# A change to a kernel

A Trainium2 kernel in raw Bass. Each change is traced through the code before it is run; then its result is given, and at the end why.

## The inputs

From the reference program:

~~~python
D_MODEL = 1024
BATCH = 1
SEQ = 512
DEPTH = 2
N_MEM = 256
HEAD_DIM = 64
ROPE_DIM = HEAD_DIM // 4
ROPE_THETA = 500000.0
RMS_EPS = 1e-6
N_TOK_HEADS = 12
N_MEM_HEADS = 4
MIX_WIDTH = (N_TOK_HEADS + N_MEM_HEADS) * HEAD_DIM
MEM_Q = N_MEM_HEADS * HEAD_DIM
D_FF = ((8 * D_MODEL // 3 + 255) // 256) * 256
Q_BLOCK = 128
DSA_KV_RANK = 128
DSA_NOPE = HEAD_DIM - ROPE_DIM
IDX_HEADS = 8
IDX_DIM = 64
DSA_TOPK_MAX = 256
DSA_COLS = [N_TOK_HEADS * HEAD_DIM, DSA_KV_RANK, ROPE_DIM,
            IDX_HEADS * IDX_DIM, IDX_DIM, IDX_HEADS, MEM_Q]
NSA_GROUPS = 2
NSA_HPG = N_TOK_HEADS // NSA_GROUPS
CMP_LEN = 32
CMP_STRIDE = 16
CMP_HIDDEN = 128
SLC_LEN = 64
SLC_TOP_MAX = 16
WIN = 512
NSA_Q_BLOCK = 64
FORCE_SCORE = 1e9
NSA_KV = NSA_GROUPS * HEAD_DIM
NSA_COLS = [N_TOK_HEADS * HEAD_DIM, NSA_KV, NSA_KV, NSA_KV, NSA_KV, NSA_KV, NSA_KV,
            N_TOK_HEADS * 3, MEM_Q]
N_A = (DEPTH + 1) // 2
N_B = DEPTH // 2
N_MIXERS = 2
N_GLA_LAYERS = (DEPTH + 1) // 2
def setup_inputs(seed=0):
    out = dict(first_inputs(seed))
    for name, value in second_inputs(seed + 1).items():
        if name != "x":
            out[name + "_2"] = value
    return out
def setup_inputs(seed=0):
    import zlib
    import numpy as np
    out = dict(_drawn_inputs(seed))
    spreads = {}
    factors = {'mem_norm': 8.0,
     'dsa_ckv_norm': 4.453,
     'nsa_cmp_pos_k': 64.0,
     'gla_b_gate_up_2': 8.0,
     'swa_sinks_2': 8.0,
     'ffn_norm': 3.913,
     'nsa_cmp_pos_v': 5.606,
     'nsa_cmp_k_w1': 4.038,
     'nsa_cmp_k_w2': 3.84}
    for name, (base, spread) in spreads.items():
        noise = np.random.default_rng([zlib.crc32(name.encode()), seed]).standard_normal(out[name].shape)
        drawn = base * np.exp(spread * noise) if base else spread * noise
        out[name] = __import__('jax').numpy.asarray(drawn.astype(out[name].dtype))
    for name, factor in factors.items():
        out[name] = (out[name] * factor).astype(out[name].dtype)
    return out
~~~

## The kernel

This version passes the check below. Parts that the changes do not touch are left out, as marked.

~~~python
from collections import namedtuple
from contextlib import ExitStack
import numpy as np
import concourse.bass as bass
from concourse import mybir
F32 = mybir.dt.float32
F32R = mybir.dt.float32r
BF16 = mybir.dt.bfloat16
I32 = mybir.dt.int32
ALU = mybir.AluOpType
ACT = mybir.ActivationFunctionType
AX = mybir.AxisListType
P = 128
SEQ, D, N_MEM, DEPTH = 512, 1024, 256, 2
KT = D // P
TT = SEQ // P
HD, ROPE = 64, 16
# ... lines 18 to 20 left out
FT = D_FF // P
HALF_FT = D_FF2 // P // 2
N_CMP = (SEQ - 32) // 16 + 1
CMP_PAIRS = 16
GLA_HEADS, GLA_CHUNK = 4, 64
N_CHUNK = SEQ // GLA_CHUNK
# ... lines 27 to 31 left out
RING = 4
RAW = 2
AHEAD = RING - 1
# ... lines 35 to 45 left out
def plan():
    jobs = [("kx", 1)] + [(f"qidx{j}", 1) for j in range(4)] + [("widxT", 0), ("ckv", 1), ("mk0.0", 1), ("ckvsum", 0), ("qmem0.0", 1)]
# ... lines 48 to 62 left out
    for stage, h in GLA_STAGES:
        jobs += {"gate": [(f"gg{h}", 1)], "keys": [(f"gket{h}", 0), (f"gatt{h}", 0)],
                 "turn": [(f"got{h}.{j}", 0) for j in range(2)]}.get(stage, [])
    for l in range(DEPTH):
        if l == 1:
# ... lines 68 to 80 stand in the diff
OWN = {f"{prefix}.{j}": 2 + j % 4 for prefix in ("cat0", "cat1", "scat") for j in range(KT)}
# ... lines 82 to 88 stand in the diff
NARROW = {"gates": 3 * TOK_HEADS, "glr": 16}
_chunks = _small = 0
for _name, _c in JOBS:
    CHUNK[_name], SMALL[_name] = _chunks, _small
    if _name not in OWN:
        JOB[_name] = len(JOB)
# ... lines 95 to 97 left out
INVERSES = [name for name, _ in JOBS if "inv" in name]
INVERSES.remove("meminv")
INVERSES[0:0] = ["inv.attn0", "inv.mem"]
for _late in ["inv.ffn0", "inv.attn1", "inv.ffn1", "inv.mixpre0", "inv.x"]:
    INVERSES.insert(INVERSES.index("inv.mixpost0"), _late)
INVERSES.insert(INVERSES.index("inv.mixpost1"), "inv.mixpre1")
# ... lines 104 to 109 stand in the diff
RESTS_BY_POOL = KT // 2
SCALED_BANK = {0: 6, 2: 7, 3: 6, 5: 4, 6: 5, 7: 7}
STAYING = [5, 6, 7]
# ... lines 113 to 116 left out
FIRST = {
         "mlppre0": "mup00.0", "mixpre1": "sk", "mlppre1": "mup10.0"}
SUMS = ["attn0", "mem", "ffn0", "attn1", "ffn1", "final", "mixpost0", "mlppre0", "mlppost0",
        "mixpre1", "mixpost1", "mlppre1", "mlppost1"]
SUMMED = ["mixpost0", "mlppost0", "mixpost1", "mlppost1"]
# ... lines 122 to 147 left out
SWA_START = [sum(P * len(key_tiles("swa", before)) for before in range(qt)) for qt in range(TT + 1)]
# ... lines 149 to 152 left out
def program(nc, A):
    with ExitStack() as ctx:
        def sb(name, shape, dt=F32, where=ctx):
            return where.enter_context(nc.sbuf_tensor(name, shape, dt))
        def sem(name):
            return ctx.enter_context(nc.semaphore(name))
# ... lines 159 to 166 left out
            k_dsa = [sb(f"k_dsa_{part}", [P, SEQ], F32R, s) for part in ("hi", "lo")]
# ... lines 168 to 197 left out
            k_nsa = [sb(f"k_nsa_{part}", [P, 4, SEQ], F32R, s) for part in ("hi", "lo")]
# ... lines 199 to 228 left out
            gla_hi = sb("gla_hi", [P, KT, SEQ], F32R, s)
# ... lines 230 to 247 left out
            gla_lo = sb("gla_lo", [P, KT, SEQ], F32R, s)
        with ExitStack() as s:
            sq_q = sb("sq_q", [P, KT, SEQ], where=s)
            sk = sb("sk", [P, SEQ], where=s)
            sv = sb("sv", [P, TT, 2, HD + 1], where=s)
            k_swa = [sb(f"k_swa_{part}", [P, 2, SEQ], F32R, s) for part in ("hi", "lo")]
# ... lines 254 to 262 left out
            mact_hi = sb("mact_hi", [P, HALF_FT, SEQ], F32R, s)
            mact_lo = sb("mact_lo", [P, HALF_FT, SEQ], F32R, s)
# ... lines 265 to 267 left out
            h_hi = sb("h_hi", [P, KT, SEQ], F32R, s)
            h_lo = sb("h_lo", [P, KT, SEQ], F32R, s)
# ... lines 270 to 273 left out
        tmp = sb("tmp", [P, 2, SEQ])
        sq = sb("sq", [P, 2, SEQ])
        sqacc = sb("sqacc", [P, SEQ])
# ... lines 277 to 281 left out
        ident = sb("ident", [P, P])
# ... lines 283 to 288 left out
        ones = sb("ones", [P, P])
        eps = sb("eps", [P, 1])
# ... lines 291 to 302 left out
        eps_out = sb("eps_out", [P, TT])
        both_halves = sb("both_halves", [P, NARROW["gates"]])
        root, inv_root = rinv[:, 0:TT], oscale[:, 0:TT]
# ... lines 306 to 309 left out
        bank = [ctx.enter_context(nc.psum_tensor(f"bank{b}", [P, SEQ], F32)) for b in range(8)]
# ... lines 311 to 342 left out
        def x_bank(k):
            return bank[2 + k][:, :]
        def scaled_bank(k):
# ... lines 346 to 351 stand in the diff
            else:
                eng.wait_ge(x_added, len(ADDED_BY_VECTOR) * b + ADDED_BY_VECTOR.index(k) + 1)
# ... lines 354 to 358 left out
        chunks_used = sem("chunks_used")
        small_done = sem("small_done")
        evacuated = [sem(f"evacuated{b}") for b in range(2)]
        consts_made = sem("consts_made")
        sq_done, sq_added = sem("sq_done"), sem("sq_added")
# ... lines 364 to 366 left out
        inverse_ready, root_ready = sem("inverse_ready"), sem("root_ready")
# ... lines 368 to 371 left out
        eps_made, halves_made = sem("eps_made"), sem("halves_made")
        gain_rounded, gain_split = sem("gain_rounded"), [sem("gain_split_even"), sem("gain_split_odd")]
        gained_sq_done, gained_sq_added = sem("gained_sq_done"), sem("gained_sq_added")
        x_normed, m_scaled = sem("x_normed"), sem("m_scaled")
# ... lines 376 to 381 stand in the diff
        dsa_masked = sem("dsa_masked")
        q1_scaled, mem_q_scaled = sem("q1_scaled"), sem("mem_q_scaled")
        cmp_scored, cmp_reduced, cmp_shifted, cmp_weighed = (sem("cmp_" + n) for n in ("scored", "reduced", "shifted", "weighed"))
        cmp_turned, cmp_moved, cmp_valued, cmp_inverted, cmp_out = (sem("cmp_" + n) for n in ("turned", "moved", "valued", "inverted", "out"))
# ... lines 386 to 410 left out
        def col(name, k=0):
            n = GAINS.index(name) * KT + k if name in GAINS else len(GAINS) * KT + EXTRA.index(name)
            return cols[:, n:n + 1]
        def wait_evacuated(eng, name, later=0):
            n = JOB[name]
            eng.wait_ge(evacuated[n % 2], n // 2 + 1 + later)
        def wait_product(eng, name, later=0):
            chunks = dict(JOBS)[name]
            if chunks:
                eng.wait_ge(chunks_used, CHUNK[name] + chunks + later)
            else:
                eng.wait_ge(small_done, SMALL[name] + 1)
        def of(name):
            return bank[OWN[name] if name in OWN else JOB[name] % 2]
# ... lines 425 to 493 left out
        def _(pool):
# ... lines 495 to 541 left out
            def shift_sink(head):
                pool.wait_ge(max_ready, UNIT0["swa"] + TT * (head + 1))
                if head >= 2:
                    pool.wait_ge(sink_ready, head - 1)
                nc.gpsimd.tensor_tensor(of_head(sink_shift, head), of_head(nmax, head), sinks[:, head:head + 1].to_broadcast([P, TT]),
# ... lines 547 to 566 stand in the diff
                return start
            def index_scores(qt, between):
# ... lines 569 to 626 left out
        def _(pe):
            def bank_free(n, per=0, i=0):
                if per or n >= 2:
                    pe.wait_ge(evacuated[n % 2], n // 2 + per // 2 * i)
            def chunk_ready(t, per=0, i=0):
                pe.wait_ge(lo_ready, t + 1 + per * i)
            def three(out, w, xs, first, last, swap=False):
                (wh, wl), (xh, xl) = w, xs
                for n, (a, b) in enumerate(((wh, xh), (wh, xl), (wl, xh))):
                    if swap:
                        a, b = b, a
                    r = nc.tensor.matmul(out, a, b, start=first and n == 0, stop=last and n == 2)
                return r
# ... lines 640 to 666 stand in the diff
                    r = rest(k)
# ... lines 668 to 675 stand in the diff
            def add_scaled(post, k):
                pe.wait_ge(m_scaled, KT * SUMMED.index(post) + LAST_ORDER.index(k) + 1)
                nc.tensor.matmul(x_bank(k), ident[:, :], tmp[:, k % 2, :], start=False, stop=True).then_inc(x_summed, 1)
            def after_norm(out, t, xs, norm):
                for k in range(KT):
                    wh, wl = slot(t, k)
# ... lines 682 to 688 left out
            def slot(t, k, width=P):
                return (w_hi[:, t % RING, k * P:k * P + width], w_lo[:, t % RING, k * P:k * P + width])
# ... lines 691 to 770 left out
            def rounded(name, k):
                pe.wait_ge(gain_rounded, KT * GAINED.index(name) + k + 1)
# ... lines 773 to 1028 left out
            def up(prefix, tiles, norm):
                n0, t0 = JOB[f"{prefix}.0"], CHUNK[f"{prefix}.0"]
                def products(u, i=0):
                    bank_free(n0 + u, 4, i)
                    chunk_ready(t0 + u, 4, i)
                    out = bank[(n0 + u) % 2][:, :]
                    for k in range(KT):
# ... lines 1036 to 1042 stand in the diff
                    for u in range(4):
                        products(u, i)
            def up_late(prefix, tiles, norm):
                n0, t0 = JOB[f"{prefix}.0"], CHUNK[f"{prefix}.0"]
# ... lines 1047 to 1059 left out
                products(second, 1, range(KT // 2, KT)).then_inc(chunks_used, 1)
                for u in range(2, 4):
                    products(tile(u), u, range(KT)).then_inc(chunks_used, 1)
# ... lines 1063 to 1072 stand in the diff
                            chunk_ready(t, step * per_tile, i)
                            ks_ = min(KT, tiles - c * KT)
                            for k in range(ks_):
                                f = c * KT + k
                                if j == 0:
# ... lines 1078 to 1083 stand in the diff
            def memory_keys(l, j):
                pe.wait_ge(mem_rest if l else mem_split, KT)
# ... lines 1086 to 1182 left out
                    column_tile("ks", norm="attn1")
# ... lines 1184 to 1353 left out
            for stage, h in GLA_STAGES:
# ... lines 1355 to 1365 left out
                    gla_outputs(h)
                elif stage == "turn":
# ... lines 1368 to 1374 stand in the diff
                        if k == 6:
                            sum_late("mixpre1")
                        r = three(of("sq0")[:, :], slot(t, k), (h_hi[:, k, :], h_lo[:, k, :]), k == 0, k == KT - 1)
                    r.then_inc(chunks_used, 1)
# ... lines 1379 to 1405 left out
                        swa_scores(1, qt)
# ... lines 1407 to 1421 stand in the diff
                    begin_sum(k + 1)
                add_scaled("mlppost1", k)
        @block.scalar
        def _(act):
# ... lines 1426 to 1431 left out
            def split_ahead(t):
                while following[0] <= min(t + AHEAD, N_CHUNKS - 1):
                    split(following[0])
                    following[0] += 1
            def product(name, c=None):
                n = dict(JOBS)[name]
                if n:
                    split_ahead(CHUNK[name] + n - 1)
                wait_product(act, name)
# ... lines 1441 to 1443 left out
            def square(k, name, src, n=SEQ, **how):
                b = 9 * SUMS.index(name)
                if b or k >= 2:
                    act.wait_ge(sq_added, b + k if k >= 2 else b)
                nc.scalar.activation(square_of(name, k, n), src, ACT.Square, **how).then_inc(sq_done, 1)
# ... lines 1449 to 1459 stand in the diff
                rounded(1)
                gain(0)
                rounded(2)
                gain(1)
                rounded(3)
                rounded(4)
                gain(2)
                rounded(5)
                gain(3)
                rounded(6)
                rounded(7)
                for n, k in enumerate(STAYING):
                    act.wait_ge(post_split[0], (KT - RESTS_BY_POOL) * b + k - RESTS_BY_POOL + 1)
                    nc.scalar.activation(x[:, k, :], added_tile(k), ACT.Copy).then_inc(x_moved, 1)
                act.wait_ge(x_moved, len(STAYING) * (b + 1))
# ... lines 1475 to 1594 left out
            def loop(t0, steps, per, body):
                split_ahead(t0 - 1)
                over = t0 + per * steps + AHEAD > N_CHUNKS
                with act.Fori(0, steps - over) as i:
                    body(i, lambda u: split(t0 + u + AHEAD, per, i))
                following[0] = t0 + per * (steps - over) + AHEAD
                if over:
                    last = steps - 1
                    body(last, lambda u: split_ahead(t0 + per * last + u))
# ... lines 1604 to 1615 left out
            def up_relu(l, half):
                t0, n0 = CHUNK[f"mup{l}{half}.0"], JOB[f"mup{l}{half}.0"]
                c0 = 2 * FT + HALF_FT * (2 * l + half)
                def body(i, ahead):
                    for f in range(4):
                        ahead(f)
                        act.wait_ge(chunks_used, t0 + f + 1 + 4 * i)
                        act.wait_ge(act_made, c0 + f - 1 + 4 * i)
                        nc.scalar.activation(sq[:, f % 2, :], bank[(n0 + f) % 2][:, :], ACT.Relu).then_inc(relu_done, 1)
# ... lines 1625 to 1631 stand in the diff
                        for c in range(per_tile):
                            ahead(j * per_tile + c)
                        act.wait_ge(evacuated[(n0 + j) % 2], (n0 + j) // 2 + 1 + step // 2 * i)
                        act.wait_ge(sq_added, 9 * SUMS.index(name) + j + step * i)
                        tile = src[:, bass.ds(step * i + j, 1), :].rearrange("p a n -> p (a n)")
                        if name in ("attn1", "final"):
                            scale = gains_at(name, j + step * i) if name == "attn1" else both_gains[:, bass.ds(j + step * i, 1)]
                            nc.scalar.activation(h_hi[:, bass.ds(step * i + j, 1), :].rearrange("p a n -> p (a n)"), tile, ACT.Identity,
                                                 scale=scale).then_inc(gain_rounded, 1)
                        nc.scalar.activation(sq[:, j % 2, :], tile, ACT.Square).then_inc(sq_done, 1)
                        if name == "final":
# ... lines 1643 to 1649 stand in the diff
            for k in range(1, KT, 2):
                act.dma_start(x[:, k, :], A["xT"][:, k, :]).then_inc(x_in[k], 16)
# ... lines 1652 to 1908 left out
            for l in range(DEPTH):
# ... lines 1910 to 1936 left out
                call(ACT.Sqrt)
                for j in range(KT - 1):
# ... lines 1939 to 1959 stand in the diff
                        act.wait_ge(x_moved, len(STAYING) * len(FOLLOWED) + k + 1)
# ... lines 1961 to 1963 left out
        def _(dve):
# ... lines 1965 to 1971 left out
            def add_square(k, name, n=SEQ, per=0, i=0):
                b = SUMS.index(name)
                dve.wait_ge(sq_done, KT * b + k + 1 + per * i)
                dve.wait_ge(sq_added, 9 * b + k + 1 + per * i)
                acc = sum_tile(name)[:, 0:n]
                nc.vector.tensor_tensor(acc, acc, square_of(name, k, n), ALU.add).then_inc(sq_added, 1)
            def last_square_apart(name):
                dve.wait_ge(sq_added, 9 * SUMS.index(name) + KT)
                dve.sem_inc(sq_added, 1)
            def roots_on_diagonal(job, n=SEQ):
                a = n // P
                wait_evacuated(dve, job)
                nc.vector.reciprocal(inv_root[:, 0:a], root[:, 0:a]).then_inc(inverse_ready, 1)
# ... lines 1985 to 2197 left out
            def up_relu(l, half):
                n0, t0 = JOB[f"mup{l}{half}.0"], CHUNK[f"mup{l}{half}.0"]
                c0, r0 = 2 * FT + HALF_FT * (2 * l + half), HALF_FT * (2 * l + half)
                with dve.Fori(0, HALF_FT // 4) as i:
                    for f in range(4):
# ... lines 2203 to 2209 left out
                        nc.vector.tensor_tensor(mact_lo[:, j, :].rearrange("p a n -> p (a n)"), tmp[:, f % 2, :],
                                                mact_hi[:, j, :].rearrange("p a n -> p (a n)").bitcast(F32), ALU.subtract).then_inc(act_ready, 1)
            def down(prefix, per_tile, step_, name, dst, add):
                n0, t0 = JOB[f"{prefix}.0"], CHUNK[f"{prefix}.0"]
                zero_sum(name)
                if name == "final":
# ... lines 2216 to 2221 stand in the diff
                        ins = nc.vector.tensor_tensor(d, d, b, ALU.add) if add else nc.vector.tensor_copy(d, b)
                        ins.then_inc(evacuated[(n0 + j) % 2], 1)
                        if name in ("attn1", "final"):
# ... lines 2225 to 2227 left out
                            hi, lo = (part[:, bass.ds(step_ * i + j, 1), :].rearrange("p a n -> p (a n)") for part in (h_hi, h_lo))
# ... lines 2229 to 2486 left out
            for l in range(DEPTH):
                if l == 1:
# ... lines 2489 to 2523 left out
                    for head in range(-1, SWA_HEADS):
# ... lines 2525 to 2534 left out
                        elif head in (0, 1):
                            rest_of_queries("swa", last - 1, sq_q[:, last - 1, :], [head])
                        elif head in (2, 3):
# ... lines 2538 to 2578 stand in the diff
                                                       ALU.mult, ALU.subtract).then_inc(post_split[0], 1)
                def add_normed_last(name):
                    rstd = inverse(f"sum.{name}")
                    b = SUMMED.index(name)
                    for k in LAST_ORDER:
                        if k < BY_PE:
                            to = tmp[:, k % 2, :]
                            if k >= 2:
                                dve.wait_ge(x_summed, k - 1)
                        else:
                            to = gained[:, k - BY_PE, :] if k < KT - 1 else scaled_bank(k)
                        nc.vector.scalar_tensor_tensor(to, m[:, k, :], col(name, k), rstd, ALU.mult, ALU.mult).then_inc(m_scaled, 1)
# ... lines 2591 to 2597 stand in the diff
                        wait_product(dve, f"sum.mlppre{l}")
                        step(nc.vector.tensor_scalar(mean_sq[:, :], of(f"sum.mlppre{l}")[:, 0:TT], EPS, None, ALU.add))
# ... lines 2600 to 2606 stand in the diff
    k, n = w.shape
    pad = -n % P
# ... lines 2609 to 2655 left out
        for half in range(2):
# ... lines 2657 to 2660 left out
    inv = 500000.0 ** (-np.arange(0, ROPE, 2, dtype=np.float64) / ROPE)
# ... lines 2662 to 2664 left out
    half = ROPE // 2
# ... lines 2666 to 2683 left out
        for name, src in (("attn", "attn_norm"), ("ffn", "ffn_norm"), ("mem", "mem_norm"), ("mixpre", "ln_mix_pre_2"),
                          ("mixpost", "ln_mix_post_2"), ("mlppre", "ln_mlp_pre_2"), ("mlppost", "ln_mlp_post_2")):
# ... lines 2686 to 2707 left out
def build(nc, arrays):
    A = {n[3:]: nc.dram_tensor(n, a.shape, mybir.dt.from_np(a.dtype), kind="ExternalInput").ap() for n, a in arrays.items()}
    A["out"] = nc.dram_tensor("out", (KT, P, SEQ), F32, kind="ExternalOutput").ap()
# ... lines 2711 to 2719 left out
~~~

## The check

Each version is built for the chip and then run in the instruction-level simulator with its race detector on. The run must end, and the outputs must be finite and agree with the reference within bounds. A version can fail by a data race, a semaphore race, a deadlock, NaN or inf, wrong values, a read of memory that it has not written, or a refusal by the build. The simulator fills memory that was never written with NaN and refuses most reads of bytes that still belong to an earlier tile.

## Change 1, to the kernel above

~~~diff
--- before.py
+++ after.py
@@ -68,13 +68,13 @@
             jobs += [("sk", 1), ("sv", 1), ("sq0", 1), ("svT", 0)] + [(f"sq{j}", 1) for j in range(1, KT)]
             jobs += [(f"scat.{j}", 0) for j in range(KT)]
         jobs += [(f"mix{l}.{j}", 1) for j in range(KT)]
-        jobs += [(f"sum.mixpost{l}", 0)]
+        jobs += [(f"sum.mixpost{l}", 0), (f"sum.mixpost{l}.b", 0)]
         for half in range(2):
             jobs += [(f"mup{l}{half}.{j}", 1) for j in range(HALF_FT)]
             if half:
                 jobs += [(f"sum.mlppre{l}", 0)]
             jobs += [(f"mdown{l}{half}.{j}", 2) for j in range(KT)]
-        jobs += [(f"sum.mlppost{l}", 0)]
+        jobs += [(f"sum.mlppost{l}", 0)] + ([] if l else [(f"sum.mlppost{l}.b", 0)])
     return [j for job in jobs for j in ([job, (inverse_of(job[0]), 0)] if job[0].startswith("sum.") and
                                         "mlppre" not in job[0] else [job])]
 JOBS = plan()
@@ -82,7 +82,8 @@
 OWN["sq0"] = 2
 OWN["sq1"] = 3
 OWN.update({f"sum.mlppre{l}": 3 for l in range(DEPTH)})
-OWN.update({f"inv.{name}": 2 for name in ("mixpost0", "mlppost0", "mixpost1")})
+for _name in ("mixpost0", "mlppost0", "mixpost1"):
+    OWN.update({f"sum.{_name}": 3, f"sum.{_name}.b": 3, f"inv.{_name}": 2, f"inv.{_name}.b": 3})
 OWN.update({f"got{h}.1": 5 for h in range(4)}, gatt0=5)
 OWN.update({f"q0.{j}": 2 + j for j in range(6)}, dsa_k=2, dsa_v=3)
 JOB, CHUNK, SMALL = {}, {}, {}
@@ -104,6 +105,9 @@
 GAINED = ["attn0", "ffn0", "attn1", "ffn1", "mixpre0", "mlppre0", "mixpre1", "mlppre1"]
 AFTER_ADD = ["mlppre0", "mixpre1", "mlppre1"]
 FOLLOWED = {"mixpost0": "mlppre0", "mlppost0": "mixpre1", "mixpost1": "mlppre1"}
+HALVES = [slice(0, SEQ // 2), slice(SEQ // 2, SEQ)]
+HALF_ORDER = [0, 1, 2, 3, 4, 5, 7, 6]
+SECOND_HALF_BANK = 5
 BY_PE = KT // 2
 ADDED_BY_POOL = [1, 4]
 ADDED_BY_VECTOR = [0, 2, 3, 5, 6, 7]
@@ -346,6 +350,14 @@
             return bank[6 + k % 2][:, :]
         def added_tile(k):
             return bank[SCALED_BANK[k]][:, :] if k in STAYING else x[:, k, :]
+        def wait_half_added(eng, b, k):
+            by_vector = [k_ for k_ in HALF_ORDER if k_ in ADDED_BY_VECTOR]
+            if k in ADDED_BY_POOL:
+                eng.wait_ge(half_added_by_pool, len(ADDED_BY_POOL) * b + ADDED_BY_POOL.index(k) + 1)
+            else:
+                eng.wait_ge(half_added, len(ADDED_BY_VECTOR) * b + by_vector.index(k) + 1)
+        def of_half(kind, post, h):
+            return f"{kind}.{post}" + (".b" if h else "")
         def wait_added(eng, b, k):
             if k in ADDED_BY_POOL:
                 eng.wait_ge(x_added_by_pool, len(ADDED_BY_POOL) * b + ADDED_BY_POOL.index(k) + 1)
@@ -376,6 +388,9 @@
         x_added, x_summed, x_moved = sem("x_added"), sem("x_summed"), sem("x_moved")
         x_added_by_pool = sem("x_added_by_pool")
         post_split = [sem("post_split_vector"), sem("post_split_gpsimd")]
+        half_projected, half_squared, half_moved = sem("half_projected"), sem("half_squared"), sem("half_moved")
+        post_rooted, half_scaled, half_added = sem("post_rooted"), sem("half_scaled"), sem("half_added")
+        half_added_by_pool, half_rounded = sem("half_added_by_pool"), sem("half_rounded")
         ckv_normed, roped = sem("ckv_normed"), sem("roped")
         idx_ready, idx_relu, idx_weighed = sem("idx_ready"), sem("idx_relu"), sem("idx_weighed")
         idx_added, idx_chain, idx_summed = sem("idx_added"), sem("idx_chain"), sem("idx_summed")
@@ -547,20 +562,27 @@
                                         ALU.add).then_inc(sink_shifted, 1)
             def rests_behind(name):
                 b = AFTER_ADD.index(name)
-                def added(k):
-                    pool.wait_ge(m_scaled, KT * b + k + 1)
-                    nc.gpsimd.tensor_tensor(x[:, k, :], x[:, k, :], tmp[:, ADDED_BY_POOL.index(k), :], ALU.add).then_inc(x_added_by_pool, 1)
+                def added(h, k):
+                    if h:
+                        pool.wait_ge(m_scaled, KT * b + k + 1)
+                    else:
+                        pool.wait_ge(half_scaled, KT * b + HALF_ORDER.index(k) + 1)
+                    part = x[:, k, HALVES[h]]
+                    nc.gpsimd.tensor_tensor(part, part, tmp[:, ADDED_BY_POOL.index(k), HALVES[h]], ALU.add).then_inc(
+                        x_added_by_pool if h else half_added_by_pool, 1)
                 def rest_of(k):
                     pool.wait_ge(gain_made, RESTS_BY_POOL * b + k + 1)
                     nc.gpsimd.tensor_tensor(h_lo[:, k, :], gained[:, k, :], h_hi[:, k, :].bitcast(F32), ALU.subtract).then_inc(post_split[1], 1)
-                added(1)
+                added(0, 1)
+                added(0, 4)
+                added(1, 1)
                 rest_of(0)
-                added(4)
+                added(1, 4)
                 for k in range(1, RESTS_BY_POOL):
                     rest_of(k)
             def norms(start, names):
                 for name in names:
-                    end = CHUNK[FIRST[name]] + AHEAD
+                    end = CHUNK[FIRST[name]] + AHEAD - (name == "mixpre1")
                     rests(start, end)
                     start = end
                     rests_behind(name)
@@ -640,27 +662,33 @@
             def filler(n, out):
                 for _ in range(n):
                     nc.tensor.matmul(out[:, 0:3 * P], ident_b[:, :], masks_b[:, :], start=True, stop=True)
-            def two_after_post(names, norm):
+            def two_after_post(names, norm, between):
                 b, tiles = AFTER_ADD.index(norm), [(CHUNK[name], of(name)[:, :]) for name in names]
                 for name in names:
                     bank_free(JOB[name])
                     chunk_ready(CHUNK[name])
-                filler(16, tiles[0][1])
-                def rounded_part(k):
-                    rounded(norm, k)
+                def rounded_part(h, k):
+                    if h:
+                        rounded(norm, k)
+                    else:
+                        pe.wait_ge(half_rounded, KT * b + HALF_ORDER.index(k) + 1)
                     for t, out in tiles:
-                        wh, wl = slot(t, k)
-                        nc.tensor.matmul(out, wh, h_hi[:, k, :], start=k == 0, stop=False)
-                        nc.tensor.matmul(out, wl, h_hi[:, k, :], start=False, stop=False)
+                        for n, w in enumerate(slot(t, k)):
+                            nc.tensor.matmul(out[:, HALVES[h]], w, h_hi[:, k, HALVES[h]], start=h == 0 and k == 0 and n == 0,
+                                             stop=False, skip_group_check=True)
                 def rest(k):
                     if k < RESTS_BY_POOL:
                         pe.wait_ge(post_split[1], RESTS_BY_POOL * b + k + 1)
                     else:
                         pe.wait_ge(post_split[0], (KT - RESTS_BY_POOL) * b + k - RESTS_BY_POOL + 1)
                     t, out = tiles[0]
-                    return nc.tensor.matmul(out, slot(t, k)[0], h_lo[:, k, :], start=False, stop=k == KT - 1)
+                    return nc.tensor.matmul(out, slot(t, k)[0], h_lo[:, k, :], start=False, stop=k == KT - 1, skip_group_check=True)
+                for n, k in enumerate(HALF_ORDER):
+                    rounded_part(0, k)
+                    if n in between:
+                        between[n]()
                 for k in range(KT):
-                    rounded_part(k)
+                    rounded_part(1, k)
                     if k in (2, 5):
                         rest(k // 3)
                 for k in range(2, KT):
@@ -668,8 +696,52 @@
                 r.then_inc(chunks_used, 1)
                 t, out = tiles[1]
                 for k in range(KT):
-                    r = nc.tensor.matmul(out, slot(t, k)[0], h_lo[:, k, :], start=False, stop=k == KT - 1)
+                    r = nc.tensor.matmul(out, slot(t, k)[0], h_lo[:, k, :], start=False, stop=k == KT - 1, skip_group_check=True)
                 r.then_inc(chunks_used, 1)
+            def tile_in_halves(post, name, hi, lo, tiles, between):
+                t, b = CHUNK[name], SUMMED.index(post)
+                bank_free(JOB[name])
+                if b:
+                    pe.wait_ge(x_moved, len(STAYING) * b)
+                for h, out in enumerate((of(name), bank[SECOND_HALF_BANK])):
+                    for f in range(tiles):
+                        if h == 0 and f % KT == 0:
+                            chunk_ready(t + f // KT)
+                        if h and f in between:
+                            between[f]()
+                        r = three(out[:, HALVES[h]], slot(t + f // KT, f % KT), (hi[:, f, HALVES[h]], lo[:, f, HALVES[h]]),
+                                  f == 0, f == tiles - 1)
+                    if h == 0:
+                        r.then_inc(half_projected, 1)
+                r.then_inc(chunks_used, dict(JOBS)[name])
+            def sums_of_whole_tiles(post):
+                out, first = of(f"sum.{post}"), post.startswith("mlppost")
+                if first:
+                    pe.wait_ge(eps_made, int(post[-1]) + 1)
+                    for a in range(TT):
+                        nc.tensor.matmul(out[:, a:a + 1], ident[:, :], eps_out[:, a:a + 1], start=a == 0, stop=False, skip_group_check=True)
+                pe.wait_ge(sq_added, 9 * SUMS.index(post) + KT)
+                for a in range(TT):
+                    nc.tensor.matmul(out[:, a:a + 1], sqacc[:, a * P:(a + 1) * P], ones[:, 0:1], start=a == 0 and not first,
+                                     stop=False, skip_group_check=True)
+            def sums_of_half(post, h):
+                out = of(f"sum.{post}")
+                if h:
+                    pe.wait_ge(sq_done, KT * SUMS.index(post) + KT)
+                    pe.wait_ge(post_rooted, 2 * SUMMED.index(post) + 1)
+                else:
+                    pe.wait_ge(half_squared, SUMMED.index(post) + 1)
+                for a in (2 * h, 2 * h + 1):
+                    r = nc.tensor.matmul(out[:, a:a + 1], sq[:, 1, a * P:(a + 1) * P], ones[:, 0:1], start=False, stop=True, skip_group_check=True)
+                r.then_inc(small_done, 1)
+            def spread_half(post, h):
+                job = of_half("inv", post, h)
+                pe.wait_ge(inverse_ready, INVERSES.index(job) + 1)
+                for a in (2 * h, 2 * h + 1):
+                    r = nc.tensor.transpose(of(job)[:, a * P:(a + 1) * P], inv_root[:, a:a + 1].to_broadcast([P, P]), ident[:, :])
+                r.then_inc(small_done, 1)
+            def sums_then_spread(post, sums, spread):
+                return {sums: lambda: sums_of_half(post, 1), spread: lambda: spread_half(post, 1)}
             def begin_sum(k):
                 pe.wait_ge(gain_rounded, KT * GAINED.index("mlppre1") + KT)
                 nc.tensor.matmul(x_bank(k), ident[:, :], x[:, k, :], start=True, stop=False)
@@ -1036,7 +1108,7 @@
                         r = three(out, slot(t0 + u, k), (h_hi[:, k, :], h_lo[:, k, :]), k == 0, k == KT - 1)
                     r.then_inc(chunks_used, 1)
                 if norm:
-                    two_after_post([f"{prefix}.0", f"{prefix}.1"], norm)
+                    two_after_post([f"{prefix}.0", f"{prefix}.1"], norm, sums_then_spread(norm.replace("mlppre", "mixpost"), 2, 6))
                     for u in range(2, 4):
                         products(u)
                 with pe.Fori(1 if norm else 0, tiles // 4) as i:
@@ -1063,10 +1135,10 @@
                 with pe.Fori(1, tiles // 4) as i:
                     for u in range(4):
                         products(tile(u, i), u, range(KT)).then_inc(chunks_used, 1)
-            def down(prefix, hi, lo, tiles, per_tile, step, before):
+            def down(prefix, hi, lo, tiles, per_tile, step, before, apart=None):
                 n0, t0 = JOB[f"{prefix}.0"], CHUNK[f"{prefix}.0"]
-                with pe.Fori(0, KT // step) as i:
-                    for j in range(step):
+                def round_of_tiles(i, js):
+                    for j in js:
                         bank_free(n0 + j, step, i)
                         for c in range(per_tile):
                             t = t0 + j * per_tile + c
@@ -1078,6 +1150,21 @@
                                     pe.wait_ge(act_ready, before + f + 1)
                                 r = three(bank[(n0 + j) % 2][:, :], slot(t, k), (hi[:, f, :], lo[:, f, :]), f == 0, f == tiles - 1)
                             r.then_inc(chunks_used, 1)
+                with pe.Fori(0, KT // step - bool(apart)) as i:
+                    round_of_tiles(i, range(step))
+                if apart:
+                    last = KT // step - 1
+                    for j in range(step - 1):
+                        bank_free(n0 + j, step, last)
+                        for f in range(tiles):
+                            t = t0 + j * per_tile + step * per_tile * last + f // KT
+                            if f % KT == 0:
+                                chunk_ready(t)
+                            r = three(bank[(n0 + j) % 2][:, :], slot(t, f % KT), (hi[:, f, :], lo[:, f, :]), f == 0, f == tiles - 1)
+                            if f % KT == KT - 1:
+                                r.then_inc(chunks_used, 1)
+                    tile_in_halves(apart, f"{prefix}.{KT - 1}", hi, lo, tiles,
+                                   {2: lambda: sums_of_whole_tiles(apart), 3: lambda: sums_of_half(apart, 0), 5: lambda: spread_half(apart, 0)})
             pe.sem_inc(transposed, 2)
             pe.sem_inc(pv_done, 2)
             pe.wait_ge(consts_made, 1)
@@ -1368,7 +1455,7 @@
                     gla_turn(h)
             for l in range(DEPTH):
                 if l == 1:
-                    two_after_post(["sk", "sv"], "mixpre1")
+                    two_after_post(["sk", "sv"], "mixpre1", sums_then_spread("mlppost0", 4, 6))
                     t = CHUNK["sq0"]
                     chunk_ready(t)
                     for k in range(KT):
@@ -1407,15 +1494,20 @@
                     for head in range(SWA_HEADS - 1):
                         swa_round(head)
                     swa_concat()
-                for j in range(l, KT):
+                for j in range(l, KT - 1):
                     column_tile(f"mix{l}.{j}", (h_hi, h_lo) if l else (gla_hi, gla_lo), gla=not l and not j)
-                sum_post(f"mixpost{l}")
+                def first_half_sums(post=f"mixpost{l}"):
+                    sums_of_whole_tiles(post)
+                    sums_of_half(post, 0)
+                tile_in_halves(f"mixpost{l}", f"mix{l}.{KT - 1}", *((h_hi, h_lo) if l else (gla_hi, gla_lo)), KT,
+                               {1: first_half_sums, 4: lambda post=f"mixpost{l}": spread_half(post, 0)})
                 for half in range(2):
                     up(f"mup{l}{half}", HALF_FT, None if half else f"mlppre{l}")
                     if half:
                         sum_squares(f"mlppre{l}")
-                    down(f"mdown{l}{half}", mact_hi, mact_lo, HALF_FT, 2, 2, 2 * FT + HALF_FT * (2 * l + half))
-                sum_post(f"mlppost{l}")
+                    down(f"mdown{l}{half}", mact_hi, mact_lo, HALF_FT, 2, 2, 2 * FT + HALF_FT * (2 * l + half),
+                         "mlppost0" if half and not l else None)
+            sum_post("mlppost1")
             begin_sum(0)
             for k in range(BY_PE):
                 if k + 1 < BY_PE:
@@ -1449,11 +1541,23 @@
             def deviation(job, **how):
                 product(job)
                 nc.scalar.activation(root[:, :], of(job)[:, 0:TT], ACT.Sqrt, **how).then_inc(evacuated[JOB[job] % 2], 1)
-            def round_gained(name):
+            def square_half(h, post, src, **how):
+                act.wait_ge(sq_added, 9 * SUMS.index(post) + KT - 1)
+                nc.scalar.activation(sq[:, 1, HALVES[h]], src, ACT.Square, **how).then_inc(sq_done if h else half_squared, 1)
+            def root_half(h, post, **how):
+                job = of_half("sum", post, h)
+                wait_product(act, job)
+                nc.scalar.activation(root[:, 2 * h:2 * h + 2], of(job)[:, 2 * h:2 * h + 2], ACT.Sqrt, **how).then_inc(post_rooted, 1)
+            def round_gained(name, between):
                 b = AFTER_ADD.index(name)
+                for n, k in enumerate(HALF_ORDER):
+                    wait_half_added(act, b, k)
+                    nc.scalar.activation(h_hi[:, k, HALVES[0]], added_tile(k)[:, HALVES[0]], ACT.Identity, scale=col(name, k)).then_inc(half_rounded, 1)
+                    if n in between:
+                        between[n]()
                 def rounded(k):
                     wait_added(act, b, k)
-                    nc.scalar.activation(h_hi[:, k, :], added_tile(k), ACT.Identity, scale=col(name, k)).then_inc(gain_rounded, 1)
+                    nc.scalar.activation(h_hi[:, k, HALVES[1]], added_tile(k)[:, HALVES[1]], ACT.Identity, scale=col(name, k)).then_inc(gain_rounded, 1)
                 def gain(k):
                     nc.scalar.activation(gained[:, k, :], x[:, k, :], ACT.Identity, scale=col(name, k)).then_inc(gain_made, 1)
                 rounded(0)
@@ -1625,7 +1729,7 @@
                         act.wait_ge(act_made, c0 + f + 1 + 4 * i)
                         nc.scalar.activation(mact_hi[:, bass.ds(4 * i + f, 1), :].rearrange("p a n -> p (a n)"), tmp[:, f % 2, :], ACT.Copy).then_inc(act_rounded, 1)
                 loop(t0, HALF_FT // 4, 4, body)
-            def down(prefix, per_tile, step, name, src):
+            def down(prefix, per_tile, step, name, src, apart=False):
                 t0, n0 = CHUNK[f"{prefix}.0"], JOB[f"{prefix}.0"]
                 def body(i, ahead):
                     for j in range(step):
@@ -1643,7 +1747,17 @@
                             act.wait_ge(gained_sq_added, j + 1 + step * i)
                             nc.scalar.activation(tmp[:, j % 2, :], tile, ACT.Square,
                                                  scale=cols[:, bass.ds(GAINS.index("final") * KT + j + step * i, 1)]).then_inc(gained_sq_done, 1)
-                loop(t0, KT // step, step * per_tile, body)
+                if not apart:
+                    loop(t0, KT // step, step * per_tile, body)
+                    return
+                loop(t0, KT // step - 1, step * per_tile, body)
+                for j in range(KT - step, KT):
+                    split_ahead(t0 + (j + 1) * per_tile - (1 if j < KT - 1 else 2))
+                    wait_evacuated(act, f"{prefix}.{j}")
+                    if j < KT - 1:
+                        square(j, name, src[:, j, :])
+                    else:
+                        square_half(0, name, src[:, j, HALVES[0]])
             act.sem_inc(probs_ready, 2)
             act.sem_inc(probT_ready[0], 1)
             act.dma_start(cols[:, :], A["cols"]).then_inc(cols_in, 16)
@@ -1939,21 +2053,29 @@
                     split_ahead(CHUNK[f"mix{l}.{j}"])
                     wait_evacuated(act, f"mix{l}.{j}")
                     square(j, f"mixpost{l}", m[:, j, :])
-                name = f"mix{l}.{KT - 1}"
-                product(name)
+                name, post = f"mix{l}.{KT - 1}", f"mixpost{l}"
+                split_ahead(CHUNK[name])
                 biased = {"bias": col("swa_b_out", KT - 1)} if l else {}
-                square(KT - 1, f"mixpost{l}", of(name)[:, :], **biased)
-                deviation(f"sum.mixpost{l}", bias=eps[:, 0:1])
-                round_gained(f"mlppre{l}")
+                act.wait_ge(half_projected, SUMMED.index(post) + 1)
+                square_half(0, post, of(name)[:, HALVES[0]], **biased)
+                root_half(0, post, bias=eps[:, 0:1])
+                def second_square():
+                    wait_product(act, name)
+                    square_half(1, post, bank[SECOND_HALF_BANK][:, HALVES[1]], **biased)
+                round_gained(f"mlppre{l}", {0: second_square, 4: lambda: root_half(1, post, bias=eps[:, 0:1])})
                 for half in range(2):
                     up_relu(l, half)
-                    down(f"mdown{l}{half}", 2, 2, *((f"mlppost{l}", m) if half else (f"mlppre{l}", x)))
-                deviation(f"sum.mlppost{l}")
+                    down(f"mdown{l}{half}", 2, 2, *((f"mlppost{l}", m) if half else (f"mlppre{l}", x)), apart=half and not l)
                 if l == 0:
-                    round_gained("mixpre1")
+                    root_half(0, "mlppost0")
+                    def second_square():
+                        act.wait_ge(half_moved, SUMMED.index("mlppost0") + 1)
+                        square_half(1, "mlppost0", m[:, KT - 1, HALVES[1]])
+                    round_gained("mixpre1", {6: second_square, 7: lambda: root_half(1, "mlppost0")})
                     for k in range(KT):
                         square(k, "mixpre1", x[:, k, :])
                 else:
+                    deviation("sum.mlppost1")
                     for k in range(BY_PE):
                         act.wait_ge(x_summed, k + 1)
                         move_x(k)
@@ -2216,6 +2338,12 @@
                     nc.vector.memset(spare[:, :], 0.0).then_inc(gained_sq_added, 2)
                 def tiles(i, last=False):
                     for j in range(step_):
+                        if last and name in FOLLOWED and j == step_ - 1:
+                            dve.wait_ge(half_projected, SUMMED.index(name) + 1)
+                            part = dst[:, KT - 1, HALVES[0]]
+                            nc.vector.tensor_tensor(part, part, bank[(n0 + j) % 2][:, HALVES[0]], ALU.add).then_inc(evacuated[(n0 + j) % 2], 1)
+                            last_square_apart(name)
+                            continue
                         b = bank[(n0 + j) % 2][:, :]
                         d = dst[:, bass.ds(step_ * i + j, 1), :].rearrange("p a n -> p (a n)")
                         dve.wait_ge(chunks_used, t0 + (j + 1) * per_tile + step_ * per_tile * i)
@@ -2538,41 +2666,73 @@
                             rest_of_queries("swa", last, sq_q[:, last, :], [head - 2])
                     concat("scat", 2)
                 zero_sum(f"mixpost{l}")
-                for j in range(KT):
+                def out_of_bank(j, to, src):
+                    if l == 0:
+                        return nc.vector.tensor_copy(to, src)
+                    return nc.vector.tensor_scalar(to, src, col("swa_b_out", j), None, ALU.add)
+                for j in range(KT - 1):
                     name = f"mix{l}.{j}"
                     wait_product(dve, name)
-                    if j == KT - 1:
-                        dve.wait_ge(sq_done, KT * SUMS.index(f"mixpost{l}") + KT)
-                    if l == 0:
-                        ins = nc.vector.tensor_copy(m[:, j, :], of(name)[:, :])
-                    else:
-                        ins = nc.vector.tensor_scalar(m[:, j, :], of(name)[:, :], col("swa_b_out", j), None, ALU.add)
-                    ins.then_inc(evacuated[JOB[name] % 2], 1)
-                    if j < KT - 1:
-                        add_square(j, f"mixpost{l}")
+                    out_of_bank(j, m[:, j, :], of(name)[:, :]).then_inc(evacuated[JOB[name] % 2], 1)
+                    add_square(j, f"mixpost{l}")
+                name = f"mix{l}.{KT - 1}"
+                dve.wait_ge(half_squared, SUMMED.index(f"mixpost{l}") + 1)
+                out_of_bank(KT - 1, m[:, KT - 1, HALVES[0]], of(name)[:, HALVES[0]]).then_inc(evacuated[JOB[name] % 2], 1)
                 last_square_apart(f"mixpost{l}")
-                def add_normed_before(name):
+                def second_half_out(post=f"mixpost{l}"):
+                    dve.wait_ge(sq_done, KT * SUMS.index(post) + KT)
+                    out_of_bank(KT - 1, m[:, KT - 1, HALVES[1]], bank[SECOND_HALF_BANK][:, HALVES[1]]).then_inc(half_moved, 1)
+                def second_half_in():
+                    wait_product(dve, f"mdown01.{KT - 1}")
+                    part = m[:, KT - 1, HALVES[1]]
+                    nc.vector.tensor_tensor(part, part, bank[SECOND_HALF_BANK][:, HALVES[1]], ALU.add).then_inc(half_moved, 1)
+                def add_normed_before(name, projection, second_half, moved_at, inverted_at):
                     follow, b = FOLLOWED[name], SUMMED.index(name)
-                    roots_on_diagonal(f"sum.{name}")
-                    wait_product(dve, f"inv.{name}")
-                    rstd = of(f"inv.{name}")[:, :]
-                    def scaled(k):
+                    by_vector = [k for k in HALF_ORDER if k in ADDED_BY_VECTOR]
+                    def inverted(h):
+                        dve.wait_ge(post_rooted, 2 * b + h + 1)
+                        nc.vector.reciprocal(inv_root[:, 2 * h:2 * h + 2], root[:, 2 * h:2 * h + 2]).then_inc(inverse_ready, 1)
+                    def scaled(h, k):
+                        of_tokens, done = HALVES[h], (half_added, x_added)[h]
                         if k in ADDED_BY_POOL:
-                            to = tmp[:, ADDED_BY_POOL.index(k), :]
+                            to = tmp[:, ADDED_BY_POOL.index(k), of_tokens]
                         else:
-                            to = bank[SCALED_BANK[k]][:, :]
+                            to = bank[SCALED_BANK[k]][:, of_tokens]
                             if k in (3, 7):
-                                dve.wait_ge(x_added, len(ADDED_BY_VECTOR) * b + {3: 1, 7: 2}[k])
-                        nc.vector.scalar_tensor_tensor(to, m[:, k, :], col(name, k), rstd, ALU.mult, ALU.mult).then_inc(m_scaled, 1)
-                    def added(k):
-                        dve.wait_ge(m_scaled, KT * b + k + 1)
-                        if b and k == STAYING[0]:
+                                dve.wait_ge(done, len(ADDED_BY_VECTOR) * b + {3: 1, 7: 2}[k])
+                            if h == 0 and SCALED_BANK[k] == SECOND_HALF_BANK:
+                                dve.wait_ge(half_moved, b + 1)
+                            for other in STAYING:
+                                if h and SCALED_BANK[other] == SCALED_BANK[k]:
+                                    dve.wait_ge(half_rounded, KT * b + HALF_ORDER.index(other) + 1)
+                        nc.vector.scalar_tensor_tensor(to, m[:, k, of_tokens], col(name, k), of(of_half("inv", name, h))[:, of_tokens],
+                                                       ALU.mult, ALU.mult).then_inc(m_scaled if h else half_scaled, 1)
+                    def added(h, k):
+                        of_tokens = HALVES[h]
+                        if h:
+                            dve.wait_ge(m_scaled, KT * b + k + 1)
+                        else:
+                            dve.wait_ge(half_scaled, KT * b + HALF_ORDER.index(k) + 1)
+                        if b and h == 0 and k == STAYING[0]:
                             dve.wait_ge(x_moved, len(STAYING) * b)
-                        nc.vector.tensor_tensor(added_tile(k), x[:, k, :], bank[SCALED_BANK[k]][:, :], ALU.add).then_inc(x_added, 1)
+                        nc.vector.tensor_tensor(added_tile(k)[:, of_tokens], x[:, k, of_tokens], bank[SCALED_BANK[k]][:, of_tokens],
+                                                ALU.add).then_inc(x_added if h else half_added, 1)
+                    inverted(0)
+                    wait_product(dve, of_half("inv", name, 0))
+                    wait_evacuated(dve, projection)
+                    for ks, k in (((0, 1), 0), ((2, 3), 2), ((4,), 3), ((5,), 5), ((7,), 7), ((6,), 6)):
+                        for k_ in ks:
+                            scaled(0, k_)
+                        added(0, k)
+                        if k == moved_at:
+                            second_half()
+                        if k == inverted_at:
+                            inverted(1)
+                    wait_product(dve, of_half("inv", name, 1))
                     for ks, k in (((0, 1), 0), ((2, 3), 2), ((4,), 3), ((5, 6), 5), ((7,), 6), ((), 7)):
                         for k_ in ks:
-                            scaled(k_)
-                        added(k)
+                            scaled(1, k_)
+                        added(1, k)
                     for k in range(RESTS_BY_POOL, KT):
                         dve.wait_ge(gain_rounded, KT * GAINED.index(follow) + k + 1)
                         nc.vector.scalar_tensor_tensor(h_lo[:, k, :], added_tile(k), col(follow, k), h_hi[:, k, :].bitcast(F32),
@@ -2591,7 +2751,7 @@
                     dve.wait_ge(m_scaled, KT * (b + 1))
                     dve.wait_ge(x_moved, len(STAYING) * len(FOLLOWED))
                     nc.vector.tensor_tensor(x[:, KT - 1, :], x[:, KT - 1, :], scaled_bank(KT - 1), ALU.add).then_inc(x_added, 1)
-                add_normed_before(f"mixpost{l}")
+                add_normed_before(f"mixpost{l}", f"mix{l}.{KT - 1}", second_half_out, 3, 5)
                 for half in range(2):
                     up_relu(l, half)
                     if half:
@@ -2600,7 +2760,7 @@
                         nc.vector.scalar_tensor_tensor(eps_out[:, :], mean_sq[:, :], EPS, mean_sq[:, :], ALU.mult, ALU.mult).then_inc(eps_made, 1)
                     down(f"mdown{l}{half}", 2, 2, f"mlppost{l}" if half else f"mlppre{l}", m, half == 1)
                 if l == 0:
-                    add_normed_before("mlppost0")
+                    add_normed_before("mlppost0", f"mdown01.{KT - 1}", second_half_in, 7, 6)
                 else:
                     add_normed_last("mlppost1")
 def by_columns(w):
~~~

### Trace

1. Diff inventory.
- `plan`/`OWN`: `.b` sum and inverse jobs for mixpost0, mlppost0 and mixpost1. Sums go to bank 3, `inv` to bank 2, `inv.b` to bank 3.
- Constants `HALVES`, `HALF_ORDER`, bank 5; helpers; eight new semaphores.
- Pool: adds tiles 1 and 4 in halves; `end` is one chunk less for mixpre1.
- PE: `two_after_post` in halves, filler gone; `tile_in_halves`, sums and spreads in halves; `down(apart)`.
- Scalar: `square_half`, `root_half`, `round_gained(between)`, `down(apart)`.
- Vector: last tile evacuated in halves; `add_normed_before` in halves.

2. Are the small jobs counted in PE order? JOBS gives sum, inv, sum.b, inv.b. PE for mixpost runs `first_half_sums` at f=1, `spread_half(0)` at f=4, then in `two_after_post` `sums_of_half(1)` at n=2 and `spread_half(1)` at n=6. For mlppost0 it is 3, 5, then 4, 6. Each increments `small_done` once, matching SMALL. The `.b` inverses follow their first halves in INVERSES, and the inserted `inv.mixpre1` stands before mixpost1. `inverse_of` is left out; the names used require it to map `sum.` to `inv.`.

3. Evacuation counts. A sum job in OWN gets no JOB number, and `root_half` increments `post_rooted` rather than `evacuated`. For last tile N, the next pair is N+1 and N+2. N+2 shares N's bank and `bank_free` waits for N. The vector queue evacuates N after `half_squared` in mixpost, so the scalar read of that bank is finished.

4. Square accounting. `zero_sum` makes 9b+1; seven adds make 9b+8. `square_half` waits 9b+7, so tile 5 has left `sq[:,1]`. `sums_of_whole_tiles` waits 9b+8. `last_square_apart` adds the ninth. `sq_done` gets seven plus one from half 1. The PE reads `sq[:,1]` half 1 before the scalar queue can reuse it: `root_half(1)` waits `small_done`.

5. Bank 3. With mixpost, a=0 has start and clears the bank's bits; columns 1 to 3 overwrite and later halves add. With mlppost0 the eps products do that first. Does the PE write columns 2:4 while the scalar engine reads 0:2? `pe.wait_ge(post_rooted, 2 * SUMMED.index(post) + 1)` orders it. The transposes into 256:512 wait on `inverse_ready`, which follows both roots. `inv` half 0 lives in bank 2, so vector reads there meet no PE write.

6. Bank 5. For b=1 and b=2 the PE waits x_moved >= 3 and 6. Scalar moves wait on `post_split[0]`, so the vector reads of the staying tiles are over too. `scaled(0,6)` writes bank 5 only after `half_moved` >= b+1. In mixpost `second_half_out` waits for the scalar square, in mlppost0 the square reads `m`. No two engines share the bank.

7. Vector order, half 0: scaled 0,1,2,3,4,5,7,6, which is `HALF_ORDER`; added 0,2,3,5,7,6, which is `by_vector`. k=3 reuses bank 6 after one add, k=7 bank 7 after two. Half 1 is 0 to 7 on `m_scaled`. Does it overwrite or collide with a scalar read? `half_rounded` is awaited for 5 in bank 4, 6 in bank 5, and 7 in bank 7, and k=2 waits for tile 7 as well. Bank 6 has no scalar reader.

8. Same-engine reads after writes need a completion wait or an explicit drain on Vector. m tile 7 half 0 is covered by `wait_evacuated(dve, projection)`. Half 1 is covered by the `half_moved` wait before `scaled(0,6)`. Adds wait on `half_scaled` or `m_scaled`.

9. Cycles in mixpost: scalar n=0 squares half 1 after the PE tile; PE n=2 sums; scalar n=4 roots; vector inverts after adding 5; PE n=6 spreads after `half_rounded` of 7. The vector queue has issued tile 7 and tile 6 before waiting on `inv.b`. For mlppost0: vector moves after adding 7, scalar n=6 squares, PE n=4 (blocked until then) sums, scalar n=7 roots, vector inverts after adding 6, PE n=6 spreads. The scalar queue never needs the blocked PE before that. Pool runs 1, 4 in half 0, then (1,1), rest 0, (1,4). Rest 0 needs `gain(0)`, which follows `rounded(1)`, already fed. It closes.

10. Does scalar rounding overwrite what the PE still reads? In mixpost1 the projection reads `h_hi`. Half 0 is written only after `half_projected`, while the second pass reads only `HALVES[1]`. Half 1 and `h_lo` are written after `inv.b`, issued behind the whole tile. In layer 0 the reads are from `gla_hi`/`gla_lo`. Whether these share bytes with `h_hi` depends on stack nesting partly left out. GLA outputs are kept apart from `h_hi` in the printed code, unlike layer 1, which suggests separate storage.

11. PSUM flags in `two_after_post`: the only start is half 0, k=0, n=0. It clears the bank; half 1's first matmul finds clear bits and overwrites. Removing the filler removes only data that start discarded. The second-half tile has its own start in bank 5.

12. Weight ring. For mdown01.7 chunks t0+14 and t0+15 are released together by the increment of 2. The scalar queue at j=7 calls `split_ahead(t0+14)`, reaching t0+17, whose slot needs only t0+13. Asking for t0+18 would have blocked the square on the unfinished tile. Pool's `- (name == "mixpre1")` ends at t0+17 too, so it does not wait for an unsplit chunk. sk and sv are t0+16 and t0+17, enough for `two_after_post`.

13. Chunk t0+18 is sq0, which formerly was split already. The PE now waits for it before `sum_late("mixpre1")`. If the scalar queue waits for that sum before its next `split_ahead`, the two block each other. After the eight mixpre1 squares the layer-1 scalar lines are left out, so neither order is shown. The Pool side resumes rests after `rests_behind`. This stays open.

14. `down(apart)` on PE: Fori covers tiles 0 to 5, then j=0 uses t0+12 and t0+13, then the halves use t0+14 and t0+15. Scalar mirrors it: three loop trips, tile 6 by `square`, tile 7 by half. Vector's special branch relies on `last=True` on the final trip, whose call is left out; the parameter predates the change. Tile parity (n0+1)%2 equals (n0+7)%2.

15. Weighing: the printed counters, banks and queue orders agree. The riskiest new access is the scalar write of `h_hi` half 0 during the projection's second pass, closed in layer 1 by `half_projected` and disjoint halves. The leading residual risk is a hang at sq0's chunk, then aliasing of the GLA buffers. The forecast is that the version passes.

Verdict before the run: it passes the check (chance of passing: 70 in 100).

### Result

The version passed the check.

## Why change 1 passed

A near version failed with a data race:

~~~text
PsumBankConflict: PSUM bank conflict (core 0): DVE WRITE(bank5) and the earlier Activation READ(bank5) both use PSUM bank 5, partitions 0-31, and nothing orders them: the earlier instruction is Activation instruction #1027 and engine DVE is only synchronized with Activation instructions through #1026.
Prior Instruction I-12857 : ACT Activation wait:S[half_added]>=6 out=[dt.float32r@h_hi_set+3072:[[4096, 128], [1, 256]]] in=[dt.float32@bank5_set:[[512, 128], [1, 256]], 0, dt.float32@cols_set+94:[[145, 128], [1, 1]], 0] func=ActivationFunctionType.Identity  update:S[half_rounded]++1
[cut]
~~~

From that version to this one:

~~~diff
--- before.py
+++ after.py
@@ -583,5 +583,5 @@
             def norms(start, names):
                 for name in names:
-                    end = CHUNK[FIRST[name]] + AHEAD
+                    end = CHUNK[FIRST[name]] + AHEAD - (name == "mixpre1")
                     rests(start, end)
                     start = end
@@ -1753,5 +1753,5 @@
                 loop(t0, KT // step - 1, step * per_tile, body)
                 for j in range(KT - step, KT):
-                    split_ahead(t0 + (j + 1) * per_tile - 1)
+                    split_ahead(t0 + (j + 1) * per_tile - (1 if j < KT - 1 else 2))
                     wait_evacuated(act, f"{prefix}.{j}")
                     if j < KT - 1:
@@ -2703,4 +2703,7 @@
                             if h == 0 and SCALED_BANK[k] == SECOND_HALF_BANK:
                                 dve.wait_ge(half_moved, b + 1)
+                            for other in STAYING:
+                                if h and SCALED_BANK[other] == SCALED_BANK[k]:
+                                    dve.wait_ge(half_rounded, KT * b + HALF_ORDER.index(other) + 1)
                         nc.vector.scalar_tensor_tensor(to, m[:, k, of_tokens], col(name, k), of(of_half("inv", name, h))[:, of_tokens],
                                                        ALU.mult, ALU.mult).then_inc(m_scaled if h else half_scaled, 1)
~~~

The half passes could most easily break in a PSUM bank that holds a staying tile. `SCALED_BANK` puts tiles 5, 6 and 7 in banks 4, 5 and 7. `round_gained` reads their first 256 columns on the scalar engine. The vector engine then writes the other 256 columns of the same bank in `scaled(1, k)`. Disjoint columns do not help: the Trainium skill's PSUM page says a bank × quadrant collides whatever the addresses.

The near version lacked the `for other in STAYING:` wait. Its message shows the scalar Identity with `wait:S[half_added]>=6`, output offset 3072 = 6 × 512 and 256 columns. That is tile 6, half 0, b = 0, read from bank 5. The vector write is not printed; it is likely `scaled(1, 6)`. `half_added` orders only the vector engine's work before the scalar read, not that read before the later vector write.

In this version `dve.wait_ge(half_rounded, KT * b + HALF_ORDER.index(other) + 1)` demands 8 for tile 6 at b = 0, since tile 6 stands last in `HALF_ORDER`. For bank 7, both tile 2 and tile 7 wait for tile 7's read, count 7; tile 5 waits for 6. The rule comes from the message and the PSUM page.

On a chip. No chip run of this version is shown, and a pass in the simulator leaves that open.

The trace in hindsight. Step 7 decided it: it asked about the collision and closed it with the `half_rounded` waits, including tile 2 in bank 7.

Step 6 is false in "No two engines share the bank": the PE writes bank 5, the scalar engine rounds tile 6 from it, and the vector engine writes both its halves. It is ordering that keeps them apart, as step 7 then found.

Step 12 recounts correctly: the last request t0+14 reaches t0+17, and Pool's end is t0+18 exclusive.

The pass settles, for the simulator, step 13's open doubt about a hang at sq0's chunk and step 10's about aliasing. Steps 2 (`inverse_of`), 10, 13 and 14 (`last=True`) rested on left-out lines. Step 15 names `h_hi` as riskiest, though the near version broke on bank 5.

To carry over. When whole-tile work in a PSUM bank is split into column halves, check that each engine's write to the second half waits for every other engine's read of the first half in that bank, including other tiles that share the bank.
